# A change to a kernel

A Trainium2 kernel in Tile. Each change is traced through the code before it is run; then its result is given, and at the end why.

## The inputs

From the reference program:

~~~python
D_MODEL = 1024
BATCH = 1
SEQ = 512
DEPTH = 2
N_HEADS = 16
HEAD_DIM = D_MODEL // N_HEADS
D_FF = ((8 * D_MODEL // 3 + 127) // 128) * 128
CONV_WIDTH = 3
CHUNK = 64
Q_BLOCK = 128
N_A_LAYERS = DEPTH // 2
N_B_LAYERS = DEPTH - N_A_LAYERS
RMS_EPS = 1e-6
FORGET_BIAS = 3.0
kernel_name = "yoco_stickbreak_fox_convffn"
_drawn_inputs = setup_inputs
def setup_inputs(seed: int = 0) -> dict:
    key = jax.random.key(seed)
    ks = jax.random.split(key, 20)
    D, F, H = D_MODEL, D_FF, N_HEADS
    def w(k, shape, fan_in):
        return jax.random.normal(k, shape, jnp.float32) * fan_in ** -0.5
    def gain(k, shape):
        return 1.0 + 0.1 * jax.random.normal(k, shape, jnp.float32)
    return {
        "x": jax.random.normal(ks[0], (BATCH, SEQ, D), jnp.float32),
        "sb_pre_g": gain(ks[1], (N_A_LAYERS, D)),
        "sb_w_qkv": w(ks[2], (N_A_LAYERS, D, 3 * D), D),
        "sb_w_o": w(ks[3], (N_A_LAYERS, D, D), D),
        "sb_post_g": gain(ks[4], (N_A_LAYERS, D)),
        "kv_norm_g": gain(ks[5], (D,)),
        "w_kvf": w(ks[6], (D, 2 * D + H), D),
        "b_f": FORGET_BIAS + 0.5 * jax.random.normal(ks[7], (H,), jnp.float32),
        "fox_pre_g": gain(ks[8], (N_B_LAYERS, D)),
        "fox_w_q": w(ks[9], (N_B_LAYERS, D, D), D),
        "fox_w_o": w(ks[10], (N_B_LAYERS, D, D), D),
        "fox_post_g": gain(ks[11], (N_B_LAYERS, D)),
        "ffn_pre_g": gain(ks[12], (DEPTH, D)),
        "w_up": w(ks[13], (DEPTH, D, 2 * F), D),
        "conv_w": w(ks[14], (DEPTH, CONV_WIDTH, 2 * F), CONV_WIDTH),
        "conv_b": 0.02 * jax.random.normal(ks[15], (DEPTH, 2 * F), jnp.float32),
        "w_down": w(ks[16], (DEPTH, F, D), F),
        "ffn_post_g": gain(ks[17], (DEPTH, D)),
    }
def setup_inputs(seed=0):
    import zlib
    import numpy as np
    out = dict(_drawn_inputs(seed))
    spreads = {}
    factors = {}
    for name, (base, spread) in spreads.items():
        noise = np.random.default_rng([zlib.crc32(name.encode()), seed]).standard_normal(out[name].shape)
        drawn = base * np.exp(spread * noise) if base else spread * noise
        out[name] = __import__('jax').numpy.asarray(drawn.astype(out[name].dtype))
    for name, factor in factors.items():
        out[name] = (out[name] * factor).astype(out[name].dtype)
    return out
~~~

## The kernel

This version passes the check below.

~~~python
from contextlib import ExitStack
import concourse.bass as bass
import concourse.tile as tile
from concourse import mybir
from concourse.masks import make_identity
from concourse._compat import with_exitstack
F32 = mybir.dt.float32
F32R = mybir.dt.float32r
AF = mybir.ActivationFunctionType
ALU = mybir.AluOpType
AX = mybir.AxisListType
P = 128
T = 512
D = 1024
KT = D // P
NB = T // P
NH = 16
HD = 64
NPAIR = NH // 2
FF = 2816
NC = FF // P
EPS = 1e-6
NEG = -1.0e30
GUARD = 2.0**60
NW = 8
EARLY = 3
POOL_ROWS = (1, 5, 7)
FILL = (4, 5)
SCALE = HD**-0.5
ZOFF = {3: 0, 2: 512, 0: 896, 1: 1024}
ZLEN = 1280
def f32(ap):
    return ap.bitcast(F32)
@with_exitstack
def tile_trunk(
    ctx: ExitStack,
    tc: tile.TileContext,
    x: bass.AP,
    sb_pre_g: bass.AP,
    sb_w_qkv: bass.AP,
    sb_w_o: bass.AP,
    sb_post_g: bass.AP,
    kv_norm_g: bass.AP,
    w_kvf: bass.AP,
    b_f: bass.AP,
    fox_pre_g: bass.AP,
    fox_w_q: bass.AP,
    fox_w_o: bass.AP,
    fox_post_g: bass.AP,
    ffn_pre_g: bass.AP,
    w_up: bass.AP,
    conv_w: bass.AP,
    conv_b: bass.AP,
    w_down: bass.AP,
    ffn_post_g: bass.AP,
    out: bass.AP,
):
    nc = tc.nc
    const = ctx.enter_context(tc.tile_pool(name="const", bufs=1))
    wp = ctx.enter_context(tc.tile_pool(name="wp", bufs=1))
    small = ctx.enter_context(tc.tile_pool(name="small", bufs=4))
    psum = ctx.enter_context(tc.tile_pool(name="psum", bufs=1, space=bass.MemoryType.PSUM))
    PS = psum.tile([P, 8, T], F32, name="PS")
    PAIRS = (4, 0, 2, 6)
    turn = {"pj": 0, "zt": 0}
    def pair_of(i):
        b = PAIRS[i % 4]
        return PS[:, b : b + 2, :]
    def bank(kind):
        b = {"pj": 4, "zt": 6}[kind] + turn[kind] % 2
        turn[kind] += 1
        return PS[:, b, :]
    ident = const.tile([P, P], F32, name="ident")
    make_identity(nc, ident)
    mask_a = const.tile([P, P], mybir.dt.bfloat16, name="mask_a")
    mask_b = const.tile([P, P], F32, name="mask_b")
    for m, op, keep, drop in ((mask_a, ALU.is_gt, 1.0, 0.0), (mask_b, ALU.is_ge, 0.0, NEG)):
        nc.gpsimd.memset(m, keep)
        nc.gpsimd.affine_select(
            out=m, in_=m, compare_op=op, fill=drop, base=0, pattern=[[-1, P]], channel_multiplier=1
        )
    mhalf = const.tile([P, 1], F32, name="mhalf")
    nc.vector.memset(mhalf, -0.5)
    H = const.tile([P, NB, D], F32, name="H")
    AH = const.tile([P, KT, T], F32R, name="AH")
    AL = const.tile([P, KT, T], F32R, name="AL")
    xf = x.rearrange("o (b p) d -> p (o b) d", p=P)
    of = out.rearrange("o (b p) d -> p (o b) d", p=P)
    cw = const.tile([P, 2, 4 * 2 * NC], F32, name="cw")
    gcol = const.tile([P, 2 * KT], F32, name="gcol")
    negb = const.tile([P, 1], F32, name="negb")
    dsel = const.tile([P, NH], F32, name="dsel")
    kind = const.tile([P, 8], F32, name="kind")
    stream = []
    made = {}
    def col_tile(w, c0, n=P, k0=0, nk=KT, g=None):
        src = w.rearrange("(k p) c -> p k c", p=P)[:, k0 : k0 + nk, c0 : c0 + n]
        return (src, nk, n, None if g is None else g + k0, nc.vector)
    def row_tile(w, k, eng=nc.vector):
        return (w[k * P : (k + 1) * P, :].rearrange("(a p) c -> p a c", p=P), 1, D, None, eng)
    def make(i):
        src, nk, n, g, eng = stream[i]
        raw = wp.tile([P, nk, n], F32, name=f"raw{i}", tag="raw", bufs=2)
        hi = wp.tile([P, nk, n], F32R, name=f"whi{i}", tag="whi", bufs=NW)
        lo = wp.tile([P, nk, n], F32R, name=f"wlo{i}", tag="wlo", bufs=NW)
        nc.sync.dma_start(raw, src)
        if g is not None:
            for k in range(nk):
                s = gcol[:, g + k : g + k + 1]
                nc.scalar.activation(hi[:, k], raw[:, k], AF.Copy, scale=s)
                nc.vector.scalar_tensor_tensor(
                    out=lo[:, k], in0=raw[:, k], scalar=s, in1=f32(hi[:, k]), op0=ALU.mult, op1=ALU.subtract
                )
            made[i] = (hi, lo)
            return
        nc.scalar.copy(hi, raw)
        h = (nk * n) // 2
        fr, fh, fl = (t.rearrange("p k c -> p (k c)") for t in (raw, f32(hi), lo))
        for s in (slice(0, h), slice(h, 2 * h)):
            eng.tensor_tensor(out=fl[:, s], in0=fr[:, s], in1=fh[:, s], op=ALU.subtract)
        made[i] = (hi, lo)
    nmade = [0]
    nused = [0]
    def ahead(n):
        while nmade[0] < min(len(stream), n):
            make(nmade[0])
            nmade[0] += 1
    def take():
        i = nused[0]
        nused[0] += 1
        ahead(i + NW)
        return made.pop(i)
    wq, wk, wv = (sb_w_qkv[0, :, j * D : (j + 1) * D] for j in range(3))
    for g in range(4):
        for pr in range(2):
            c0 = (2 * g + pr) * P
            qk = [col_tile(wq, c0), col_tile(wk, c0)]
            v = [col_tile(wv, g * 256, 256, 4 * j, 4) for j in range(2)]
            stream += qk if pr else qk + v if g else v + qk
    stream += [row_tile(sb_w_o[0], k, nc.gpsimd if k in POOL_ROWS else nc.vector) for k in range(KT)]
    def ffn_stream(l):
        s = []
        for c in range(NC):
            s += [col_tile(w_up[l], c * P), col_tile(w_up[l], FF + c * P)]
        return s + [row_tile(w_down[l], k) for k in range(NC)]
    stream += ffn_stream(0)
    for g in range(4):
        for pr in range(2):
            c0 = (2 * g + pr) * P
            qk = [col_tile(fox_w_q[0], c0, g=KT), col_tile(w_kvf, c0, g=0)]
            v = [col_tile(w_kvf, D + g * 256, 256, 4 * j, 4, g=0) for j in range(2)]
            stream += qk if pr else qk + v if g else v + qk
    stream += [row_tile(fox_w_o[0], k, nc.gpsimd if k in POOL_ROWS else nc.vector) for k in range(KT)]
    stream += ffn_stream(1)
    users = []
    def ins(i):
        return getattr(i, "ins", i)
    def act_table(name):
        with ExitStack() as stack:
            for i in users[-8:]:
                stack.enter_context(tc.issue_after(i))
            ld = nc.scalar.preload_act_table_set(name)
        return tc.issue_after(ins(ld))
    def uses_table(i):
        users.append(ins(i))
    def w_stationary(ps, w, t0=0, t1=T, m=P):
        hi, lo = w
        n = 3 * KT
        i = 0
        for k in range(KT):
            for a, b in ((hi, AH), (hi, AL), (lo, AH)):
                nc.tensor.matmul(ps, a[:, k, :m], b[:, k, t0:t1], start=i == 0, stop=i == n - 1)
                i += 1
    def rstd_of(ss):
        nc.gpsimd.tensor_scalar(ss[:, 2:3], ss[:, 0:1], 1.0 / D, EPS, op0=ALU.mult, op1=ALU.add)
        nc.gpsimd.tensor_tensor(out=ss[:, 3:4], in0=ss[:, 2:3], in1=mhalf, op=ALU.pow)
        return ss[:, 3:4]
    def pre_block(b, g, t4, junk):
        ss = small.tile([P, 4], F32, name="ss")
        nc.scalar.activation(junk, H[:, b, :], AF.Square, accum_out=ss[:, 0:1])
        r = rstd_of(ss)
        if g is None:
            nc.scalar.activation(t4, H[:, b, :], AF.Copy, scale=r)
        else:
            nc.vector.scalar_tensor_tensor(out=t4, in0=H[:, b, :], scalar=r, in1=g, op0=ALU.mult, op1=ALU.mult)
        ps = pair_of(b).rearrange("p a (k c) -> p (a k) c", c=P)
        for k in range(KT):
            nc.tensor.transpose(ps[:, k, :], t4[:, k * P : (k + 1) * P], ident)
        sl = slice(b * P, (b + 1) * P)
        nc.scalar.copy(AH[:, :, sl], ps)
        nc.vector.tensor_tensor(out=AL[:, :, sl], in0=ps, in1=f32(AH[:, :, sl]), op=ALU.subtract)
    def post_block(b, y, g, t4, junk):
        ss = small.tile([P, 4], F32, name="ss")
        nc.scalar.activation(junk, y, AF.Square, accum_out=ss[:, 0:1])
        nc.vector.tensor_tensor(out=t4, in0=y, in1=g, op=ALU.mult)
        r = rstd_of(ss)
        nc.vector.scalar_tensor_tensor(
            out=H[:, b, :], in0=t4, scalar=r, in1=H[:, b, :], op0=ALU.mult, op1=ALU.add
        )
    def finish(b, y, g, t4, junk):
        ss = small.tile([P, 4], F32, name="ss")
        for c in range(2):
            s = slice(c * 512, (c + 1) * 512)
            nc.scalar.activation(junk[:, s], y[:, c, :], AF.Square, accum_out=ss[:, c : c + 1])
            nc.vector.tensor_tensor(out=t4[:, s], in0=y[:, c, :], in1=g[:, s], op=ALU.mult)
            nc.gpsimd.tensor_scalar(
                ss[:, 2:3], ss[:, c : c + 1], 1.0 / D, ss[:, 2:3] if c else EPS, op0=ALU.mult, op1=ALU.add
            )
        nc.gpsimd.tensor_tensor(out=ss[:, 3:4], in0=ss[:, 2:3], in1=mhalf, op=ALU.pow)
        for c in range(2):
            s = slice(c * 512, (c + 1) * 512)
            nc.vector.scalar_tensor_tensor(
                out=H[:, b, s], in0=t4[:, s], scalar=ss[:, 3:4], in1=H[:, b, s], op0=ALU.mult, op1=ALU.add
            )
            nc.sync.dma_start(of[:, b, s], H[:, b, s])
    def gain(pool, g):
        t = pool.tile([P, D], F32, name="g", tag="g", bufs=2)
        nc.sync.dma_start(t, g.rearrange("(o d) -> o d", o=1).broadcast_to([P, D]))
        return t
    class Attn:
        def __init__(self, pool, fox):
            self.pool, self.fox = pool, fox
            self.oT = pool.tile([P, NPAIR, T], F32, name="oT", bufs=1)
            self.qk = {}
            self.v = {}
            self.KL = [pool.tile([P, 2, T], F32R, name=f"KL{i}", bufs=1) for i in range(2)]
            if fox:
                self.QJ = [pool.tile([P, 2, T], F32R, name=f"QJ{i}", bufs=1) for i in range(2)]
            else:
                for t in self.KL:
                    nc.gpsimd.memset(f32(t[64:128, 0, :]), 0.0)
                    nc.gpsimd.memset(f32(t[0:64, 1, :]), 0.0)
                R = pool.tile([P, ZLEN], mybir.dt.bfloat16, name="R", bufs=1)
                nc.vector.memset(R, 1.0)
                for b in range(NB):
                    e = ZOFF[b] + (b + 1) * P
                    nc.vector.memset(R[:, e - 1 : e], 0.0)
                self.R = R
        def gates(self):
            pool = self.pool
            raw = pool.tile([P, KT, NH], F32, name="fraw", tag="ot", bufs=2)
            hi = pool.tile([P, KT, 8, NH], F32R, name="fhi", tag="QS", bufs=2)
            lo = pool.tile([P, KT, 8, NH], F32R, name="flo", tag="KH", bufs=2)
            nc.sync.dma_start(raw, w_kvf.rearrange("(k p) c -> p k c", p=P)[:, :, 2 * D :])
            for k in range(KT):
                s = gcol[:, k : k + 1]
                rk = raw[:, k : k + 1, :].broadcast_to([P, 8, NH])
                nc.scalar.activation(hi[:, k], rk, AF.Copy, scale=s)
                nc.vector.scalar_tensor_tensor(
                    out=lo[:, k], in0=rk, scalar=s, in1=f32(hi[:, k]), op0=ALU.mult, op1=ALU.subtract
                )
            ps = PS[:, PAIRS[0] + 1, :]
            ws = [t.rearrange("p k r h -> p k (r h)") for t in (hi, lo)]
            for t0 in (0, T // 2):
                w_stationary(ps[:, t0 : t0 + T // 2], ws, t0, t0 + T // 2)
            e = pool.tile([P, T], F32, name="ge", tag="ot", bufs=2)
            u = pool.tile([P, T], F32, name="gu", tag="ot", bufs=2)
            c = pool.tile([P, T], F32, name="gc", tag="PH", bufs=2)
            nc.scalar.activation(e, ps, AF.Exp, scale=-1.0, bias=negb)
            nc.vector.tensor_scalar(u, ps, -1.0, negb, op0=ALU.mult, op1=ALU.add)
            nc.scalar.activation(e, e, AF.Ln, bias=1.0)
            nc.vector.scalar_tensor_tensor(out=u, in0=e, scalar=17.0, in1=u, op0=ALU.min, op1=ALU.max)
            nc.vector.memset(e, 1.0)
            nc.vector.tensor_tensor_scan(c, e, u, 0.0, ALU.mult, ALU.add)
            ch = pool.tile([P, T], F32R, name="ch", tag="PL", bufs=2)
            cl = pool.tile([P, T], F32R, name="cl", tag="PL", bufs=2)
            nc.scalar.activation(ch, c, AF.Copy, scale=-1.0)
            nc.vector.scalar_tensor_tensor(out=cl, in0=c, scalar=-1.0, in1=f32(ch), op0=ALU.mult, op1=ALU.subtract)
            ST = pool.tile([P, T], F32R, name="ST", tag="PH", bufs=2)
            MV = pool.tile([P, T], F32R, name="MV", bufs=1)
            for t, j in ((ST, 0), (MV, 2)):
                nc.vector.tensor_scalar(
                    t, f32(ch), kind[:, 2 * j : 2 * j + 1], kind[:, 2 * j + 1 : 2 * j + 2], op0=ALU.mult, op1=ALU.add
                )
                nc.vector.scalar_tensor_tensor(
                    out=t, in0=f32(cl), scalar=kind[:, 2 * j + 2 : 2 * j + 3], in1=f32(t), op0=ALU.mult, op1=ALU.add
                )
            self.MV = MV
            for t in self.QJ:
                for o, h in ((slice(64, 128), 0), (slice(0, 64), 1)):
                    nc.scalar.copy(t[o, h, :], f32(ST[o]))
        def gate_keys(self, p):
            KL = self.qk[p][3]
            for o, h in ((slice(64, 128), 0), (slice(0, 64), 1)):
                s = dsel[o, 2 * p + h : 2 * p + h + 1]
                nc.gpsimd.tensor_scalar(KL[o, h, :], f32(self.MV[o]), s, 1.0, op0=ALU.mult, op1=ALU.mult)
        def project(self, p, halves=1, banks=None):
            pool = self.pool
            QS = pool.tile([P, 2, T], F32R, name="QS", bufs=2)
            KH = pool.tile([P, 2, T], F32R, name="KH", bufs=2)
            KL = self.KL[p % 2]
            w = take()
            ps = PS[:, banks[0], :] if banks else bank("pj")
            n = T // halves
            for j in range(halves):
                w_stationary(ps[:, j * n : (j + 1) * n], w, j * n, (j + 1) * n)
            A, B = slice(0, 64), slice(64, 128)
            for s, o, h in ((A, B, 0), (B, A, 1)):
                nc.scalar.mul(QS[s, h, :], ps[s], SCALE)
                if self.fox:
                    nc.scalar.mul(self.QJ[p % 2][s, h, :], ps[s], SCALE)
                nc.vector.scalar_tensor_tensor(
                    out=QS[o, h, :], in0=ps[s], scalar=SCALE, in1=f32(QS[s, h, :]),
                    op0=ALU.mult, op1=ALU.subtract,
                )
            w = take()
            ps = PS[:, banks[1], :] if banks else bank("pj")
            for j in range(halves):
                w_stationary(ps[:, j * n : (j + 1) * n], w, j * n, (j + 1) * n)
            for s, o, h in ((A, B, 0), (B, A, 1)):
                nc.scalar.copy(KH[s, h, :], ps[s])
                nc.scalar.copy(KH[o, h, :], ps[s])
                nc.vector.tensor_tensor(out=KL[s, h, :], in0=ps[s], in1=f32(KH[s, h, :]), op=ALU.subtract)
            self.qk[p] = (QS, KH, self.QJ[p % 2] if self.fox else QS, KL)
            if self.fox and p:
                self.gate_keys(p)
        def project_v(self, g, banks=None):
            V = [self.pool.tile([P, NB, 2, P], F32R, name="V", bufs=3) for _ in range(2)]
            w0, w1 = take(), take()
            per = 1 if banks else 2
            for b0 in range(0, NB, per):
                ps = PS[:, banks[b0], :256] if banks else bank("pj")
                for b in range(b0, b0 + per):
                    sl = slice(b * P, (b + 1) * P)
                    o = slice((b - b0) * 256, (b - b0 + 1) * 256)
                    i = 0
                    for k in range(KT):
                        hi, lo = (w0, w1)[k // 4]
                        for a, m in ((AH, hi), (AH, lo), (AL, hi)):
                            nc.tensor.matmul(ps[:, o], a[:, k, sl], m[:, k % 4, :], start=i == 0, stop=i == 3 * KT - 1)
                            i += 1
                pv = ps.rearrange("p (b j h d) -> p j b h d", b=per, j=2, d=HD)
                for j in range(2):
                    v = V[j][:, b0 : b0 + per]
                    nc.scalar.copy(v[:, :, :, 0:HD], pv[:, j])
                    nc.vector.tensor_tensor(
                        out=v[:, :, :, HD:], in0=pv[:, j], in1=f32(v[:, :, :, 0:HD]), op=ALU.subtract
                    )
            self.v[2 * g], self.v[2 * g + 1] = V
        def head(self, p, hh):
            pool, fox = self.pool, self.fox
            QS, KH, QJ, KL = self.qk[p]
            V = self.v[p]
            z = PS[:, 0:3, :].rearrange("p a c -> p (a c)")
            passes = [(QS[:, hh, :], KH[:, hh, :]), (QJ[:, hh, :], KL[:, hh, :])]
            for b in (3, 2, 0, 1):
                n = (b + 1) * P
                for i, (a, m) in enumerate(passes):
                    nc.tensor.matmul(
                        z[:, ZOFF[b] : ZOFF[b] + n], a[:, b * P : (b + 1) * P], m[:, :n],
                        start=i == 0, stop=i == len(passes) - 1,
                    )
            E = pool.tile([P, ZLEN], F32, name="ec", tag="ec", bufs=2 if fox else 4)
            zz = z[:, :ZLEN]
            def masked(t, mask, op):
                d = t[:, 384:ZLEN].rearrange("p (a c) -> p a c", c=128)[:, 0:7:3, :]
                m = mask.rearrange("p (o c) -> p o c", o=1).broadcast_to([P, 3, P])
                nc.vector.tensor_tensor(out=d, in0=d, in1=m, op=op)
                d = t[:, ZOFF[0] : ZOFF[0] + P]
                nc.vector.tensor_tensor(out=d, in0=d, in1=mask, op=op)
            if fox:
                masked(z, mask_b, ALU.add)
                st = small.tile([P, 12], F32, name="st")
                for b in (3, 2, 0, 1):
                    sl = slice(ZOFF[b], ZOFF[b] + (b + 1) * P)
                    nc.vector.reduce_max(st[:, b : b + 1], z[:, sl], axis=AX.X, negate=True)
                    i = nc.scalar.activation(
                        E[:, sl], z[:, sl], AF.Exp, bias=st[:, b : b + 1], accum_out=st[:, 4 + b : 5 + b]
                    )
                    uses_table(i)
                nc.vector.reciprocal(st[:, 8:12], st[:, 4:8])
                for b in (3, 2, 0, 1):
                    sl = slice(ZOFF[b], ZOFF[b] + (b + 1) * P)
                    (nc.vector if b == NB - 1 else nc.gpsimd).tensor_scalar(
                        E[:, sl], E[:, sl], st[:, 8 + b : 9 + b], 1.0, op0=ALU.mult, op1=ALU.mult
                    )
            else:
                C = pool.tile([P, ZLEN], F32, name="ec", tag="ec", bufs=4)
                nc.scalar.activation(E, zz, AF.Exp)
                nc.vector.tensor_scalar(E, E, GUARD, None, op0=ALU.min)
                masked(E, mask_a, ALU.mult)
                nc.scalar.activation(C, E, AF.Ln, bias=1.0)
                nc.vector.tensor_tensor_scan(C[:, ::-1], self.R[:, ::-1], C[:, ::-1], 0.0, ALU.mult, ALU.add)
                uses_table(nc.scalar.activation(C, C, AF.Exp, scale=-1.0))
                nc.vector.tensor_tensor(out=E, in0=E, in1=C, op=ALU.mult)
            av = PS[:, 3, :]
            i = 0
            for js in ((0,), (1, 3), (2,)):
                zt = bank("zt")
                o = 0
                for j in js:
                    for b in range(j, NB):
                        tr = nc.tensor.transpose(
                            zt[:, o : o + P], E[:, ZOFF[b] + j * P : ZOFF[b] + (j + 1) * P], ident
                        )
                        o += P
                PH = pool.tile([P, T], F32R, name="PH", bufs=2)
                PL = pool.tile([P, T], F32R, name="PL", bufs=2)
                nc.scalar.copy(PH[:, :o], zt[:, :o])
                nc.vector.tensor_tensor(out=PL[:, :o], in0=zt[:, :o], in1=f32(PH[:, :o]), op=ALU.subtract)
                o = 0
                for j in js:
                    n = (NB - j) * P
                    for m in (PH, PL):
                        mm = nc.tensor.matmul(
                            av[:, j * P :], V[:, j, hh, :], m[:, o : o + n],
                            start=i == 0, stop=i == 7,
                        )
                        i += 1
                    o += n
            s = slice(64 * hh, 64 * hh + 64)
            o = slice(64 - 64 * hh, 128 - 64 * hh)
            ot = pool.tile([P, T], F32, name="ot", tag="ot", bufs=2 if self.fox else 1)
            nc.scalar.copy(ot[s], av[o])
            nc.vector.tensor_tensor(out=self.oT[s, p, :], in0=av[s], in1=ot[s], op=ALU.add)
            return ins(tr), ins(mm)
        def run(self):
            self.project_v(0, PAIRS)
            if self.fox:
                self.gates()
                self.project(0, 2, (PAIRS[1] + 1, PAIRS[2] + 1))
                self.gate_keys(0)
            else:
                self.project(0, 2, (PAIRS[0] + 1, PAIRS[1] + 1))
            for p in range(NPAIR):
                self.head(p, 0)
                if p + 1 < NPAIR:
                    self.project(p + 1)
                end = self.head(p, 1)
                if p % 2 and p + 1 < NPAIR:
                    self.project_v((p + 1) // 2)
            for p in range(NPAIR):
                nc.scalar.copy(AH[:, p, :], self.oT[:, p, :])
                (nc.gpsimd if p < 4 else nc.vector).tensor_tensor(
                    out=AL[:, p, :], in0=self.oT[:, p, :], in1=f32(AH[:, p, :]), op=ALU.subtract
                )
            return end
    def unit(b, k, n, a, w, cols=(0, 1)):
        y = pair_of(b)
        sl = slice(b * P, (b + 1) * P)
        ah, al = a
        hi, lo = w
        for i, (s, m) in enumerate(((ah, hi), (ah, lo), (al, hi))):
            for c in cols:
                mm = nc.tensor.matmul(
                    y[:, c, :], s[:, sl], m[:, 0, c * 512 : (c + 1) * 512],
                    start=k == 0 and i == 0, stop=k == n - 1 and i == 2,
                )
        return ins(mm)
    def flat_pair(i):
        return pair_of(i).rearrange("p a c -> p (a c)")
    def out_proj(done, heads_end):
        w = {}
        after = []
        one = [(1, k) for k in range(KT)]
        order = [(0, k) for k in range(KT - 2)] + one[: FILL[0]] + [(0, KT - 2), heads_end[0]]
        order += one[FILL[0] : FILL[1]] + [heads_end[1]] + one[FILL[1] :]
        order += [(0, KT - 1)] + [(b, k) for b in (2, 3) for k in range(KT)]
        for step in order:
            if not isinstance(step, tuple):
                after.append(step)
                continue
            b, k = step
            if k not in w:
                w[k] = take()
            with ExitStack() as stack:
                for i in after:
                    stack.enter_context(tc.issue_after(i))
                after = [unit(b, k, KT, (AH[:, k, :], AL[:, k, :]), w[k])]
            if k == KT - 1:
                done(b)
    def down_proj(lhs, done, final, last=4):
        held = []
        for k in range(NC):
            w = take()
            a = lhs(k)
            if k >= NC - last:
                held.append((k, a, w))
                continue
            for b in (0, 2, 3, 1):
                end = unit(b, k, NC, a, w)
        for b in range(NB):
            for cols in ((0,), (1,)) if final and b == NB - 1 else ((0, 1),):
                with tc.issue_after(end):
                    for k, a, w in held:
                        end2 = unit(b, k, NC, a, w, cols)
                end = end2
            done(b)
    def ffn_phase(l, heads_end, post_g, next_g, final):
        with tc.tile_pool(name=f"ffn{l}", bufs=2) as pool:
            g1 = gain(pool, post_g)
            g2 = gain(pool, ffn_pre_g[l])
            junk = pool.tile([P, D], mybir.dt.bfloat16, name="junk", bufs=1)
            def mixed(b):
                t4 = pool.tile([P, D], F32, name="t4", tag="t4", bufs=3)
                post_block(b, flat_pair(b), g1, t4, junk)
                pre_block(b, g2, t4, junk)
            out_proj(mixed, heads_end)
            act = pool.tile([P, NC, T], F32, name="act", bufs=1)
            def up(c, w, t0, t1):
                for i in range(2):
                    w_stationary(pair_of(c)[:, i, t0:t1], w[i], t0, t1)
            def gate(c):
                y = pair_of(c)
                hc2 = pool.tile([P, 2, T], F32, name="hc", tag="t4", bufs=3)
                hs = []
                for i in range(2):
                    col = cw[:, l, :].rearrange("p (w c) -> p w c", w=4)[:, :, i * NC + c]
                    hc = hc2[:, i, :]
                    nc.scalar.activation(hc, y[:, i, :], AF.Identity, scale=col[:, 2:3], bias=col[:, 3:4])
                    for s in (1, 2):
                        nc.vector.scalar_tensor_tensor(
                            out=hc[:, s:], in0=y[:, i, : T - s], scalar=col[:, 2 - s : 3 - s], in1=hc[:, s:],
                            op0=ALU.mult, op1=ALU.add,
                        )
                    hs.append(hc)
                uses_table(nc.scalar.activation(hs[0], hs[0], AF.Gelu_apprx_tanh))
                nc.vector.tensor_tensor(out=act[:, c, :], in0=hs[0], in1=hs[1], op=ALU.mult)
            with act_table("gelu_apprx_tanh_and_others"):
                ws = [(take(), take()) for _ in range(EARLY)]
                for t0 in (0, T // 2):
                    for c in range(EARLY):
                        up(c, ws[c], t0, t0 + T // 2)
                for c in range(EARLY):
                    gate(c)
                for c in range(EARLY, NC):
                    up(c, (take(), take()), 0, T)
                    gate(c)
            def lhs(k):
                ah = pool.tile([P, T], F32R, name="ah", bufs=4)
                al = pool.tile([P, T], F32R, name="al", bufs=4)
                nc.scalar.copy(ah, act[:, k, :])
                nc.vector.tensor_tensor(out=al, in0=act[:, k, :], in1=f32(ah), op=ALU.subtract)
                return ah, al
            g3 = gain(pool, ffn_post_g[l])
            def fed(b):
                t4 = pool.tile([P, D], F32, name="t4", tag="t4", bufs=3)
                if final and b == NB - 1:
                    finish(b, pair_of(b), g3, t4, junk)
                    return
                post_block(b, flat_pair(b), g3, t4, junk)
                if final:
                    nc.sync.dma_start(of[:, b, :], H[:, b, :])
                else:
                    pre_block(b, next_g, t4, junk)
            down_proj(lhs, fed, final)
    with tc.tile_pool(name="pre", bufs=2) as pool:
        junk = pool.tile([P, D], mybir.dt.bfloat16, name="junk", bufs=1)
        nc.sync.dma_start(H[:, 0, :], xf[:, 0, :])
        g1 = gain(pool, sb_pre_g[0])
        nc.sync.dma_start(H[:, 1, :], xf[:, 1, :])
        ahead(2)
        nc.sync.dma_start(H[:, 2, :], xf[:, 2, :])
        nc.sync.dma_start(H[:, 3, :], xf[:, 3, :])
        ahead(4)
        for b in range(NB):
            t4 = pool.tile([P, D], F32, name="t4", tag="t4", bufs=3)
            pre_block(b, g1, t4, junk)
        nb = 2 * NC
        for l in range(2):
            rows = [conv_w[l, w].rearrange("(c p) -> c p", p=P) for w in range(3)]
            rows.append(conv_b[l].rearrange("(c p) -> c p", p=P))
            for i in range(2):
                t = pool.tile([2 * nb, P], F32, name="crow")
                nc.sync.dma_start(t[0:nb], rows[2 * i])
                nc.sync.dma_start(t[nb : 2 * nb], rows[2 * i + 1])
                ps = bank("zt")[:, : 2 * nb]
                nc.tensor.transpose(ps, t, ident[: 2 * nb, : 2 * nb])
                nc.vector.tensor_copy(cw[:, l, 2 * i * nb : 2 * (i + 1) * nb], ps)
        t = pool.tile([2 * KT, P], F32, name="grow")
        nc.sync.dma_start(t[0:KT], kv_norm_g.rearrange("(k p) -> k p", p=P))
        nc.sync.dma_start(t[KT:], fox_pre_g[0].rearrange("(k p) -> k p", p=P))
        ps = bank("zt")[:, : 2 * KT]
        nc.tensor.transpose(ps, t, ident[: 2 * KT, : 2 * KT])
        nc.vector.tensor_copy(gcol, ps)
        t = pool.tile([P, NH], F32, name="bf")
        nc.sync.dma_start(t, b_f.rearrange("(o h) -> o h", o=1).broadcast_to([P, NH]))
        nc.vector.reduce_sum(dsel, ident.rearrange("p (g h) -> p h g", h=NH), axis=AX.X)
        nc.vector.tensor_tensor(out=t, in0=t, in1=dsel, op=ALU.mult)
        nc.vector.reduce_sum(negb, t, axis=AX.X, negate=True)
        r = small.tile([P, 4], F32, name="rows")
        nc.vector.reduce_sum(r, ident.rearrange("p (h j c) -> p j h c", h=2, j=4), axis=AX.XY)
        nc.vector.tensor_copy(kind[:, 0:1], r[:, 0:1])
        nc.vector.tensor_tensor(out=kind[:, 1:2], in0=r[:, 2:3], in1=r[:, 3:4], op=ALU.add)
        nc.vector.tensor_copy(kind[:, 2:3], r[:, 1:2])
        nc.vector.tensor_scalar(kind[:, 4:5], r[:, 2:3], -1.0, None, op0=ALU.mult)
        nc.vector.tensor_tensor(out=kind[:, 5:6], in0=r[:, 0:1], in1=r[:, 1:2], op=ALU.add)
        nc.vector.tensor_scalar(kind[:, 6:7], r[:, 3:4], -1.0, None, op0=ALU.mult)
    with tc.tile_pool(name="attn0", bufs=2) as pool:
        with act_table("natural_log_exp_and_others"):
            end = Attn(pool, False).run()
    ffn_phase(0, end, sb_post_g[0], None, False)
    with tc.tile_pool(name="attn1", bufs=2) as pool:
        with act_table("natural_log_exp_and_others"):
            end = Attn(pool, True).run()
    ffn_phase(1, end, fox_post_g[0], None, True)
_INS = [
    "x", "sb_pre_g", "sb_w_qkv", "sb_w_o", "sb_post_g", "kv_norm_g", "w_kvf", "b_f", "fox_pre_g", "fox_w_q",
    "fox_w_o", "fox_post_g", "ffn_pre_g", "w_up", "conv_w", "conv_b", "w_down", "ffn_post_g",
]
_OUTS = [((1, T, D), "float32")]
def kernel(**inputs):
    import numpy as np
    import concourse.bacc as bacc
    from concourse.bass_utils import run_bass_kernel_spmd
    nc = bacc.Bacc("TRN2", target_bir_lowering=False, num_devices=1)
    arrays, args = {}, []
    for name in _INS:
        a = np.ascontiguousarray(np.asarray(inputs[name]))
        arrays[name + "_dram"] = a
        args.append(nc.dram_tensor(name + "_dram", a.shape, mybir.dt.from_np(a.dtype), kind="ExternalInput").ap())
    for i, (shape, dt) in enumerate(_OUTS):
        args.append(nc.dram_tensor(f"out_{i}_dram", shape, getattr(mybir.dt, dt), kind="ExternalOutput").ap())
    with tile.TileContext(nc, schedule_with_timeline_sim=True) as tc:
        tile_trunk(tc, *args)
    nc.finalize()
    return run_bass_kernel_spmd(nc, [arrays], core_ids=[0]).results[0]["out_0_dram"]
~~~

## The check

Each version is built for the chip and then run in the instruction-level simulator with its race detector on. The run must end, and the outputs must be finite and agree with the reference within bounds. A version can fail by a data race, a semaphore race, a deadlock, NaN or inf, wrong values, a read of memory that it has not written, or a refusal by the build. The simulator fills memory that was never written with NaN and refuses most reads of bytes that still belong to an earlier tile. Tile gives a tile its slot at its first write; tiles of one tag take their slots in the order in which the code first writes them, while other ready work may be reordered; a deadlock over slots is found when the kernel is built. The race detector takes semaphore waits and drains, with what follows from them, as order. Queue order serves between TensorE's matmuls and transposes, except in the row-tile case below; on another engine it does not order a compute instruction's write after an earlier compute instruction's read, whatever the distance. It also counts as data races, when nothing orders them, two engines on one PSUM bank and 32-partition quadrant, reads included; two matmuls from different row tiles of one tiling mode into one bank and quadrant; and two Pool instructions in which different Q7 cores both read or both write the same 16 partitions, the cores being counted from each operand's start partition. A wait on an engine's compute instruction covers its earlier compute instructions. Most reads of SBUF or PSUM bytes last written under another tensor's name are refused, padding included.

## Change 1, to the kernel above

~~~diff
--- before.py
+++ after.py
@@ -23,8 +23,8 @@
 NEG = -1.0e30
 GUARD = 2.0**60
 NW = 8
+NRAW = 4
 EARLY = 3
-POOL_ROWS = (1, 5, 7)
 FILL = (4, 5)
 SCALE = HD**-0.5
 ZOFF = {3: 0, 2: 512, 0: 896, 1: 1024}
@@ -95,12 +95,12 @@
     made = {}
     def col_tile(w, c0, n=P, k0=0, nk=KT, g=None):
         src = w.rearrange("(k p) c -> p k c", p=P)[:, k0 : k0 + nk, c0 : c0 + n]
-        return (src, nk, n, None if g is None else g + k0, nc.vector)
-    def row_tile(w, k, eng=nc.vector):
-        return (w[k * P : (k + 1) * P, :].rearrange("(a p) c -> p a c", p=P), 1, D, None, eng)
+        return (src, nk, n, None if g is None else g + k0)
+    def row_tile(w, k):
+        return (w[k * P : (k + 1) * P, :].rearrange("(a p) c -> p a c", p=P), 1, D, None)
     def make(i):
-        src, nk, n, g, eng = stream[i]
-        raw = wp.tile([P, nk, n], F32, name=f"raw{i}", tag="raw", bufs=2)
+        src, nk, n, g = stream[i]
+        raw = wp.tile([P, nk, n], F32, name=f"raw{i}", tag="raw", bufs=NRAW)
         hi = wp.tile([P, nk, n], F32R, name=f"whi{i}", tag="whi", bufs=NW)
         lo = wp.tile([P, nk, n], F32R, name=f"wlo{i}", tag="wlo", bufs=NW)
         nc.sync.dma_start(raw, src)
@@ -114,10 +114,8 @@
             made[i] = (hi, lo)
             return
         nc.scalar.copy(hi, raw)
-        h = (nk * n) // 2
-        fr, fh, fl = (t.rearrange("p k c -> p (k c)") for t in (raw, f32(hi), lo))
-        for s in (slice(0, h), slice(h, 2 * h)):
-            eng.tensor_tensor(out=fl[:, s], in0=fr[:, s], in1=fh[:, s], op=ALU.subtract)
+        nc.scalar.activation(lo, raw, AF.Copy, scale=-1.0)
+        nc.gpsimd.dma_start(lo, raw, accum_op=ALU.add)
         made[i] = (hi, lo)
     nmade = [0]
     nused = [0]
@@ -137,7 +135,7 @@
             qk = [col_tile(wq, c0), col_tile(wk, c0)]
             v = [col_tile(wv, g * 256, 256, 4 * j, 4) for j in range(2)]
             stream += qk if pr else qk + v if g else v + qk
-    stream += [row_tile(sb_w_o[0], k, nc.gpsimd if k in POOL_ROWS else nc.vector) for k in range(KT)]
+    stream += [row_tile(sb_w_o[0], k) for k in range(KT)]
     def ffn_stream(l):
         s = []
         for c in range(NC):
@@ -150,7 +148,7 @@
             qk = [col_tile(fox_w_q[0], c0, g=KT), col_tile(w_kvf, c0, g=0)]
             v = [col_tile(w_kvf, D + g * 256, 256, 4 * j, 4, g=0) for j in range(2)]
             stream += qk if pr else qk + v if g else v + qk
-    stream += [row_tile(fox_w_o[0], k, nc.gpsimd if k in POOL_ROWS else nc.vector) for k in range(KT)]
+    stream += [row_tile(fox_w_o[0], k) for k in range(KT)]
     stream += ffn_stream(1)
     users = []
     def ins(i):
~~~

### Trace

1. The diff, hunk by hunk.
   - Constants: `NRAW = 4` is added and `POOL_ROWS` is removed.
   - `col_tile` and `row_tile`: the returned tuple goes from five fields to four, losing the engine.
   - `make`: the unpack follows, and tag `raw` in pool `wp` goes from 2 buffers to 4.
   - `make`, path without gain: two half-tile subtractions on `eng` become a ScalarE Copy with scale -1 into `lo`, then a Pool-queue DMA from `raw` that accumulates into `lo`.
   - The two `row_tile` list lines for `sb_w_o` and `fox_w_o` lose their engine argument.
   - No PSUM bank and no explicit semaphore is touched.

2. Names and tuples. `src, nk, n, g = stream[i]` has four targets. `col_tile` returns `(src, nk, n, None if g is None else g + k0)` and `row_tile` returns `(..., 1, D, None)`. `ffn_stream` calls `row_tile(w_down[l], k)` with two arguments. `POOL_ROWS` was used only in the two lists, and both uses are gone. `NRAW` is defined at module level before its use. The Python is consistent.

3. Arithmetic of the new residual. `nc.scalar.copy(hi, raw)` stores r(raw) in float32r. `activation(lo, raw, AF.Copy, scale=-1.0)` stores r(-raw). Rounding that is symmetric in sign makes this -hi. The DMA then gives lo = -hi + raw, which is what `tensor_tensor(... subtract)` gave. For a weight near 1/32, both leave the same small remainder. The sign is right, so wrong values do not come from here.

4. Do the three writes and reads have an order? `raw` is written by the sync DMA and read by two ScalarE instructions and the new DMA. `lo` is written by ScalarE, then read and written by the DMA, then read by matmuls. Would an accumulate start before ScalarE's write lands? All are accesses to named tiles, so Tile traces ScalarE to DMA as write-then-write on `lo` and generates the semaphore. The Trainium skill's DMA page warns that an accumulating DMA reads its destination first and writes it later, with nothing holding the bytes between. Here each `lo` tile gets exactly one accumulate, and its matmul readers wait for it. No second writer falls in that gap.

5. Is the DMA legal on its queue? The same page ties accumulation and casting to SWDGE. The destination is `F32R`, which it counts as a cast from a float32 source. The line says `nc.gpsimd.dma_start`, so the queue is right for both. Whether both in one DMA are accepted, the Trainium skill does not say. Shapes agree: `lo` and `raw` are both `[P, nk, n]`, SBUF to SBUF.

6. Slot order for `raw`. Loads `raw0`..`raw3` now take four slots, and `raw4` waits for the releases of `raw0`, whose last reader is the accumulate. That reader needs only `lo0`, which has its slot at ScalarE's write. No cycle arises: `whi` and `wlo` still have 8 slots and `take` still runs `ahead(i + NW)`.

7. Space: every `raw` tile is 8·128, 4·256 or 1·1024 floats, so 4096 bytes a partition. Two more buffers cost 8192 bytes. Is there room? The persistent pools, in bytes, with small tiles padded to 32:
   - `const`: `ident` 512, `mask_a` 256, `mask_b` 512, `mhalf` 32, `H`, `AH`, `AL` 16384 each (49152), `cw` 1408, `gcol` 64, `negb` 32, `dsel` 64, `kind` 32. Sum 52064.
   - `wp`: `raw` 4·4096 = 16384, `whi` 32768, `wlo` 32768. Sum 81920; it was 73728.
   - `small`, 4 buffers: `ss` 128, `st` 256, `rows` 128. Sum 512.
   - Together 134496; it was 126304.

8. `attn0` is opened while those stay open: `oT` 16384, two `KL` 8192, `R` 2560, `QS` 8192, `KH` 8192, `V` 3·4096 = 12288, `ec` 4·5120 = 20480, `PH` 4096, `PL` 4096, `ot` 1·2048. Sum 86528. The total is 134496 + 86528 = 221024 bytes; before the change it was 212832.

9. The limit. The Trainium skill's SBUF page gives 224 KiB active less 16 KiB of descriptor scratch, about 208 KiB, or 212992 bytes. The old total lies 160 bytes under that, which agrees with a passing kernel and with `ot` having `bufs=2 if self.fox else 1`. The new total lies 8032 bytes over. Could the scratch be handed back? The new accumulate is itself an SWDGE DMA, whose descriptor rings live in that carveout, so the printed change points the other way.

10. The other phases, for confirmation. `attn1`: `oT` 16384, `KL` 8192, `QJ` 8192, `QS` and `KH` 16384, `V` 12288, `ec` 10240, `PH` and `PL` 8192, `ot` 4096, `MV` 2048; 86016, total 220512. `ffn`: `g` 8192, `junk` 2048, `t4` 12288, `act` 45056, `ah` and `al` 16384; 83968, total 218464. Each fitted before (212320 and 210272), and each is now over. Nothing in the diff shrinks another tag to pay for the 8192 bytes.

11. Weighing. Order, values and slot turns in the new residual path close. The cast-with-accumulate DMA remains an open legality question, and it would also end in a build refusal. The certain fault is space: pool `attn0` cannot be placed beside 16384 bytes of `raw`, on any schedule and before any simulation. The forecast is that the build refuses the kernel for lack of SBUF.

Verdict before the run: the build refuses it (chance of passing: 6 in 100).

### Result

The version was refused by the build.

~~~text
ValueError: Not enough space for pool "attn0" with 84.5 kb per partition, max_allocated=0 in MemoryType.SB. There was 76.5 kb per partition left
  Pool allocated at kernel.py:587
  line 613, in kernel: tile_trunk(tc, *args)
~~~

## Trying a fix

Steps 7 to 10 found this fault. The message's 84.5 kb is step 8's 86528 bytes for pool "attn0"; its 76.5 kb is what step 7's 134496 leaves. `NRAW = 4` set it off. The repair must return 8192 bytes there and nearly as much in `attn1` and `ffn`; `NRAW` reaches all three.

~~~diff
--- before.py
+++ after.py
@@ -24,5 +24,5 @@
 GUARD = 2.0**60
 NW = 8
-NRAW = 4
+NRAW = 2
 EARLY = 3
 FILL = (4, 5)
~~~

With two `raw` slots the totals return to 212832, 212320 and 210272 bytes, which fitted before. The accumulate stays on the Pool queue. `raw2` waits for the accumulate of `raw0`, which needs no later load, so no slot cycle arises. The open risk is the DMA itself: the build may refuse a float32 source accumulated into an `F32R` destination, or the cast may round `raw` before the add and lose the residual. Chance of passing: 57 in 100.

The patched version passed the check.

The run confirms that `NRAW = 2` lets every pool be placed and that the accumulate from `raw` into the `F32R` tile `lo` passes the check; nothing was run on a chip. The patch cures the fault and gives up the two added `raw` buffers, keeping the DMA residual. The try's "nearly as much in `attn1` and `ffn`" is false for `ffn`: 218464 - 212832 is 5632 bytes. Its 76.5 kb is also only near to what 134496 leaves by step 9's limit, which is 78496 bytes, or 76.66 kb. One way of keeping `NRAW = 4` would be cuts either in pools that stay open or in all three later pools.

## Why change 1 failed

The deciding rule comes from the build's message: a pool must fit in what the pools still open leave. The Trainium skill's SBUF page supplies the roughly 208 KiB usable. Before the change, `bufs=2` on tag `raw` kept `wp` small enough for `attn0`, the largest of the three later pools that the trace sums.

On a chip. The build refuses this version, so no program exists and nothing reaches a chip.

The trace in hindsight. The forecast was right. Steps 7 and 8 decided it, and their sums recount correctly, as do the `attn1` and `ffn` sums of step 10.

Step 9's "160 bytes under" and "8032 bytes over" are not confirmed. The step's own figures leave 78496 bytes (76.66 kb), while the message prints 76.5 kb. Taken as exact, that is 78336 bytes, a spare of 0 before the change and an excess of 8192. Rounding 76.66 to one decimal would print 76.7, so about 160 bytes that the step did not count may explain the difference; the message does not show it.

Step 5's open doubt, a Pool-queue DMA that both accumulates and writes `F32R`, is settled for the check by the patched version, which keeps `raw` as the source and passed.

To carry over. When a change raises `bufs` of a tag in a pool that stays open, multiply the tile's bytes per partition by the added buffers and check that every pool opened later, `attn0` here, still fits in what is left.
